# A change to a kernel

A Trainium2 kernel in raw Bass. Each change is traced through the code before it is run; then its result is given, and at the end why.

## The inputs

From the reference program:

~~~python
D_MODEL = 2048
BATCH = 1
SEQ = 256
DEPTH = 1
HEAD_DIM = 128
ATTN_Q_HEADS = 8
ATTN_KV_HEADS = 2
ATTN_GROUP = ATTN_Q_HEADS // ATTN_KV_HEADS
WINDOW = 128
ATTN_BLOCK = 128
ROPE_THETA = 10000.0
RET_HEADS = 8
RET_QK_DIM = 128
RET_V_DIM = 256
RET_CHUNK = 128
PEER_HEADS = 8
PEER_N_KEYS = 128
PEER_N_EXPERTS = PEER_N_KEYS * PEER_N_KEYS
PEER_TOPK = 16
PEER_KEY_DIM = 256
PEER_HALF_DIM = PEER_KEY_DIM // 2
PEER_TOKEN_BLOCK = 128
NORM_EPS = 1e-6
ATTN_Q_W = ATTN_Q_HEADS * HEAD_DIM
ATTN_KV_W = ATTN_KV_HEADS * HEAD_DIM
RET_QK_W = RET_HEADS * RET_QK_DIM
RET_V_W = RET_HEADS * RET_V_DIM
IN_WIDTHS = (ATTN_Q_W, ATTN_KV_W, ATTN_KV_W, RET_QK_W, RET_QK_W, RET_V_W, RET_V_W, D_MODEL, D_MODEL)
IN_WIDTH = ATTN_Q_W + 2 * ATTN_KV_W + 2 * RET_QK_W + 2 * RET_V_W + 2 * D_MODEL
D_MIX = D_MODEL
ATT_HEADS = (D_MIX // 2) // HEAD_DIM
D_ATT = ATT_HEADS * HEAD_DIM
D_RNN = D_MIX - D_ATT
RNN_BLOCKS = 8
RNN_BLOCK = D_RNN // RNN_BLOCKS
CONV_WIDTH = 4
LRU_C = 8.0
def setup_inputs(seed=0):
    out = dict(first_inputs(seed))
    for name, value in second_inputs(seed + 1).items():
        if name != "x":
            out[name + "_2"] = value
    return out
def setup_inputs(seed=0):
    import zlib
    import numpy as np
    out = dict(_drawn_inputs(seed))
    spreads = {}
    factors = {'attn_sinks': 3.276,
     'mix_norm_2': 3.021,
     'b_forget_2': 3.424,
     'q_norm_2': 8.0,
     'k_norm_2': 4.865,
     'b_rec_gate_2': 21.521,
     'b_in_gate_2': 8.0,
     'ple_norm_2': 64.0,
     'ffn_norm_2': 6.499}
    for name, (base, spread) in spreads.items():
        noise = np.random.default_rng([zlib.crc32(name.encode()), seed]).standard_normal(out[name].shape)
        drawn = base * np.exp(spread * noise) if base else spread * noise
        out[name] = __import__('jax').numpy.asarray(drawn.astype(out[name].dtype))
    for name, factor in factors.items():
        out[name] = (out[name] * factor).astype(out[name].dtype)
    return out
~~~

## The kernel

This version passes the check below. Parts that the changes do not touch are left out, as marked.

~~~python
import concourse.bass as bass
from concourse import mybir
from contextlib import ExitStack
P = 128
D = 2048
T2 = 2
KC = D // P
CH = 512
SLOTS = 4
UNIT = 4096
HEADS = 8
HD = 128
EXPERTS = 32
DE = 256
CAP = 64
# ... lines 16 to 24 left out
GATE_A, GATE_R = P1W, P1W + D
Q2, K2, V2, RN2, P2W = 0, 1024, 2048, 3072, 4096
W2_F, W2_RX, W2_RG = 3072, 3080, 4104
DOWN_ROWS = 3
def order_of_units():
    order = [("in", u) for u in range(30)]
    gates = [[("gate", 0, n, which, half) for which in range(2) for half in range(2)] for n in range(4)]
# ... lines 32 to 42 stand in the diff
    return order + [("ple", j) for j in range(8)]
IN1 = [(QA, 1024), (KA, 512), (QR, 1024), (KR, 1024), (VR, 1024), (VR + 1024, 1024), (GR, 1024), (GR + 1024, 1024)]
SETS = 15
# ... lines 46 to 64 stand in the diff
        spare = [3] if 12 <= n < P else [4] if n >= P else []
        ring = [0, 1, 2] + spare
        b = min(ring, key=lambda b: seen.get(b, (-1, 0))[0])
        earlier, count = seen.get(b, (None, 0))
        rows.append((b, earlier, count + 1))
        seen[b] = (n, count + 1)
    return rows
UP_ROWS = rows_of_up()
# ... lines 73 to 80 left out
CHUNK_E = [("rx", 0), ("rx", 1), ("q", 0), ("q", 1), ("k", 0), ("k", 1), ("rg", 0), ("rg", 1),
           ("v", 0), ("v", 1)]
def steps_of_first_block():
    after = {3: [("rope", 0)], 4: [("x1",)], 5: [("rope", 1)], 6: [("tr", QA, QA, 1024)], 7: [("tr", KA, KA, 256)],
             9: [("S", 0), ("S", 1)], 11: [("T", 0), ("T", 1)], 12: [("V", 0), ("V", 1)], 13: [("rope", 2)],
             14: [("rope", 3)], 16: [("tr", QR, QR, 1024)], 18: [("tr", KR, KR, 1024)], 20: [("gains",)]}
# ... lines 87 to 89 left out
def steps_beside_picks():
    pe, act, dve = {}, {}, {}
# ... lines 92 to 103 stand in the diff
        put(pe, x + 3, "keys", 0, c)
        put(act, x + 4, "keys", 0, c)
# ... lines 106 to 114 stand in the diff
    put(dve, x + 2, "rope1", 0)
    put(pe, x + 3, "turn_in1", 0, QA, 6)
# ... lines 117 to 159 left out
        put(act, y + j // 2 * 2 + 1, "turn_ret", j)
    at = y + 4
# ... lines 162 to 171 stand in the diff
            elif name == "att":
                put(dve, x + 1, "weigh", c)
            elif name == "ret":
# ... lines 175 to 184 left out
            else:
                y = x + 2 * (c // 2)
                put(act, y + 1, "query", 1, c)
# ... lines 188 to 191 left out
        if name == "mix":
            put(dve, x + 4, "sum1", 1)
            put(act, x + 5, "root1", 1)
# ... lines 195 to 201 stand in the diff
        put(act, start - 2, "root2", t)
        if t == 1:
# ... lines 204 to 206 left out
            put(pe, start - 3, "route", 0, range(KC))
# ... lines 208 to 212 left out
        put(dve, start - 1, "rstd2", t)
        for i, key in enumerate([key for key in ORDER if key[:2] == ("in2", t)]):
# ... lines 215 to 223 stand in the diff
        put(dve, start + 1 + 3 * hop, "soft2", t)
        for c in range(6):
            put(act, x[c] + hop, "in2", t, c)
        for j in range(2):
            put(pe, x[j] + hop + 1, "turn_rx", t, j)
            put(act, x[j] + 2 * hop + 1, "turn_rx", t, j)
        y = x[1] + 3 * hop + 1
        put(dve, y, "conv", t)
        y += 2
        for g in range(2):
            put(pe, y + g * (1 + hop), "gates2", t, g)
            put(act, y + g * (1 + hop) + hop, "gates2", t, g)
        y += 1 + hop
        put(pe, y + hop + 1, "sums", t)
        put(act, y + 2 * hop + 1, "sums", t)
        put(dve, y + 2 * hop + 1, "sums", t)
        z = y + 2 * hop if t == 0 else start + 10
        put(act, z, "lru1", t)
        put(dve, z + hop, "lru1", t)
        put(act, z + 2 * hop, "lru2", t)
        put(dve, z + 3 * hop, "lru2", t)
        for w in range(2):
            y = x[3 + 2 * w]
            put(dve, y + 2 * hop, "qk1", t, w)
            put(act, y + 3 * hop, "qk", t, w)
            put(dve, y + 4 * hop, "qk2", t, w)
            put(pe, y + 4 * hop + 1, "turn_qk", t, w)
            put(act, y + 5 * hop + 1, "turn_qk", t, w)
        y += 5 * hop + 2
        for c in (6, 7):
            put(act, x[c] + hop, "in2", t, c)
        for j in range(2):
            r = max(y, x[6 + j] + hop + 1)
            put(pe, r, "turn_rg", t, j)
            put(dve, r + hop, "turn_rg", t, j)
        for c in (8, 9):
            put(act, max(x[c] + hop, r + 2 * hop), "in2", t, c)
# ... lines 261 to 273 left out
        else:
            a = max(y, r - 1, x[9] - 2)
            for g in range(2):
# ... lines 277 to 282 left out
                put(act, a + g + 1, "T", n)
# ... lines 284 to 290 stand in the diff
                put(pe, y + 1, "turn3", 1, c)
                put(dve, y, "turn3", 1, c)
                put(pe, y + 2, "route", 1, range(4 * c, 4 * c + 4))
        put(dve, y + 3 * hop, "sum3", t)
        put(act, y + 4 * hop, "root3", t)
        put(dve, y + 5 * hop, "rstd3", t)
    ticks = max(pe) + 1
    return pe, act, dve, fifth, ticks
def two_blocks(nc, A, consts, out):
# ... lines 300 to 305 left out
    with ctx:
# ... lines 307 to 310 left out
        H = sb("H", [P, T2, D])
        XT = sb("XT", [P, T2, D])
        XS = sb("XS", [P, T2, D])
        W = sb("W", [P, SLOTS, UNIT])
# ... lines 315 to 318 left out
        WR = sb("WR", [P, KC, 36])
        WF = sb("WF", [P, KC, 8])
# ... lines 321 to 323 left out
        GP = sb("GP", [P, KC])
# ... lines 325 to 337 left out
        P1 = big[:, 0:2 * P1W].rearrange("p (t n) -> p t n", t=2)
        KDEC = big[:, 15360:16384].rearrange("p (h d) -> p h d", h=8)
        IN = big[:, 18432:18688].rearrange("p (b c) -> p b c", b=2)
        STATE = P1[:, 1, GR:GR + D].rearrange("p (h e) -> p h e", h=8)
# ... lines 342 to 360 left out
        P2 = big[:, 0:12288].rearrange("p (t n) -> p t n", t=2)[:, :, 0:P2W]
# ... lines 362 to 379 left out
        XTE = XS[:, :, :].rearrange("p b (k s) -> p b k s", k=KC)
# ... lines 381 to 438 left out
        bank = [ctx.enter_context(nc.psum_tensor(f"bank{i}", [P, CH], f32)) for i in range(8)]
        w_loaded = [sem(f"w_loaded{s}") for s in range(SLOTS)]
        w_used = sem("w_used")
# ... lines 442 to 462 left out
        mixed, turned1, kept1, sums_ready, root_ready, inverted = (
            sem(n) for n in ("mixed", "turned1", "kept1", "sums_ready", "root_ready", "inverted"))
# ... lines 465 to 497 left out
        gu_loaded = [sem(f"gu_loaded{s}") for s in range(SLOTS)]
# ... lines 499 to 501 left out
        ple_loaded, up_done, out_ready, out_stored = (
# ... lines 503 to 509 stand in the diff
            return D if key[1] == 1 and key[0] in WIDE else 1024 if key[0] in ("in2", "out2") and key[1] == 0 else CH
# ... lines 511 to 517 stand in the diff
            return W[:, half_slot(half, e), :].rearrange("p (g n) -> p g n", g=2)
        def packed(k):
# ... lines 520 to 522 left out
        def down_row(n):
            b = n % DOWN_ROWS
            return W[:, 2 + b // 2, (b % 2) * D:(b % 2 + 1) * D]
        def up_row(n):
            b = UP_ROWS[n][0]
            return (W[:, 3, D:2 * D], XS[:, 0, :], XS[:, 1, :], XT[:, 0, :], XT[:, 1, :])[b]
# ... lines 529 to 544 left out
        def query_out(t, c):
            return bank[4 + (c if t else c % 2)]
# ... lines 547 to 560 left out
        def att(n):
            if n < 2:
                return P1, QA, KA, VA, SM1[:, n, :, :], PT1[:, n:n + 1, :]
            return (P1, QA, KA, VA, SMQ, PTQ) if n < 4 else (P2, Q2, K2, V2, SM, PT)
        @block.sync
        def _(sp):
            w_in, w_ab, w_rb, w_out = A["w_in"][0], A["w_attn_branch"][0], A["w_ret_branch"][0], A["w_out"][0]
            w_q, w2, w_out2, w_pg = A["w_peer_query"][0], A["w_in_2"][0], A["w_out_2"][0], A["w_ple_gate_2"][0]
            col = {"q": Q2, "k": K2, "v": V2, "rx": W2_RX, "rg": W2_RG}
            def rows(w, half, c):
                return w.rearrange("(k p) n -> p k n", p=P)[:, 8 * half:8 * half + 8, ds(c, CH)]
            wide_from = {"gate_a": w_in[:, GATE_A:GATE_A + D], "gate_r": w_in[:, GATE_R:GATE_R + D], "att": w_ab,
                         "ret": w_rb, "mix": w_out, "query": w_q}
# ... lines 574 to 590 stand in the diff
                    return rows(w_in, key[4], (GATE_R if key[3] else GATE_A) + CH * key[2])
                if kind == "att":
                    return rows(w_ab, 0, CH * key[2])
                if kind == "ret":
# ... lines 595 to 602 stand in the diff
                if kind == "out2":
                    return rows(w_out2, key[3], CH * key[2])
                return rows(w_pg, key[1] % 2, CH * (key[1] // 2))
            def load(i):
                if EARLIER[i] is not None:
                    sp.wait_ge(w_used, EARLIER[i] + 1)
                sp.dma_start(slot(i, columns(ORDER[i])), source(ORDER[i])).then_inc(w_loaded[SLOT[i]], 16)
# ... lines 610 to 624 left out
            for i in range(9, INDEX["mix", 0, 0, 0]):
                load(i)
            sp.wait_ge(ret_kept, HEADS)
# ... lines 628 to 643 stand in the diff
            for i in range(INDEX["in2", 1, 1, 0], UG):
                load(i)
# ... lines 646 to 649 left out
            def load_half(half, e, expert):
                to = half_of(half, e)
                loaded = gu_loaded[half_slot(half, e)]
                run = slice(half * D, (half + 1) * D)
# ... lines 654 to 657 left out
            for half in range(2):
                for e in range(2):
                    sp.wait_ge(w_used, UG - 3 + 2 * half + e)
# ... lines 661 to 687 left out
            for j in range(8):
                if j < SLOTS:
                    sp.wait_ge(gu_loaded[SLOT[UG + j]], n_rounds * (32 * PAIRS) + 32)
# ... lines 691 to 697 left out
        def _(pool):
            pool.wait_ge(w_used, 2)
# ... lines 700 to 712 left out
            pool.wait_ge(w_used, 8)
# ... lines 714 to 718 left out
            pool.wait_ge(w_used, INDEX["query", 0, 1, 0])
            pool.wait_ge(merged, 4)
            pool.wait_ge(keys_turned, 2)
            for n in range(PICKS):
# ... lines 723 to 728 left out
                pool.indirect_dma_start(down_row(n), None, down_t, row).then_inc(down_in[n % DOWN_ROWS], 16)
                b, earlier, _ = UP_ROWS[n]
# ... lines 731 to 737 stand in the diff
            n_rounds = pool.value_load(rounds[0:1, 0:1], min_val=1, max_val=MAX_ROUNDS)
# ... lines 739 to 757 left out
        def _(pe):
            turns = 0
            def xt(k, t):
                return XT[:, t, k * P:(k + 1) * P]
            def turn_raw():
                for k in range(KC):
# ... lines 764 to 770 left out
            def unit_in(u):
# ... lines 772 to 774 left out
                pe.wait_ge(w_loaded[SLOT[u]], LANDED[u])
                for k in range(8):
                    if q == 0 and k % 4 == 0:
                        pe.wait_ge(xt_act if k else xt_dve, half + 1)
                    mm = pe.matmul(bank[q % 4][:, :], xt(8 * half + k, 0), slot(u)[:, k, :],
                                   start=half == 0 and k == 0, stop=half == 1 and k == 7)
                mm.then_inc(w_used, 1)
# ... lines 782 to 789 stand in the diff
                    last = pe.transpose(out[:, b * P:(b + 1) * P], src[:, b * P:(b + 1) * P], ident)
                return last
            def gate_unit(n, which, half):
# ... lines 793 to 797 left out
                unit(("gate", 0, n, which, half), gate_out(gi)[:, :], lambda k: xt(8 * half + k, 0), half == 0, half == 1)
            def att_unit(n):
# ... lines 800 to 805 left out
                unit(("att", 0, n), bank[branch_bank(n)][:, :], lambda k: P1[:, 0, QA + k * P:QA + (k + 1) * P], True, True)
            def ret_unit(n, half):
                unit(("ret", 0, n, half), bank[branch_bank(n) + 1][:, :],
# ... lines 809 to 812 left out
            def bank_free(name, c):
# ... lines 814 to 818 left out
                elif name in ("gate_r", "att"):
                    pe.wait_ge(gate_kept, 8 + 4 * (name == "att") + c + 1)
                elif name == "ret":
                    pe.wait_ge(weighed, c + 1)
                elif name == "mix":
                    pe.wait_ge(merged_kept, 4 + c + 1)
# ... lines 825 to 845 stand in the diff
                if half == 0 and c < 2:
# ... lines 847 to 851 left out
                unit(("mix", 0, c, half), mix_out(0, c)[:, :],
                     lambda k: P1[:, 0, GR + (8 * half + k) * P:GR + (8 * half + k + 1) * P], half == 0, half == 1)
            def turn1(t, c):
                pe.wait_ge(mixed, 4 * t + c + 1)
                if t == 0 and c >= 2:
                    pe.wait_ge(kept1, c - 1)
                elif t == 0:
# ... lines 859 to 873 stand in the diff
                    pe.wait_ge(qt_kept, c)
                elif t == 0:
                    pe.wait_ge(kept1, 4)
# ... lines 877 to 887 left out
            def route(t, ks):
                for k in ks:
                    mm = pe.matmul(bank[4 if t == 0 else 6][:, 0:36], xt(k, t), WR[:, k, :], start=k == 0, stop=k == KC - 1)
                if ks[-1] == KC - 1:
                    mm.then_inc(routed, 1)
            def turn(src, n):
# ... lines 894 to 899 left out
                for c in range(0, n, CH):
# ... lines 901 to 905 left out
                    last.then_inc(turned, 1)
# ... lines 907 to 913 stand in the diff
                    if j == 0 and g == 0:
# ... lines 915 to 917 left out
                    for k in range(ks):
                        mm = pe.matmul(bank[4 + c][:, :], xt(ks * j + k, 1), slot(i, width)[:, k, c * CH:(c + 1) * CH],
                                       start=j == 0 and k == 0, stop=ks * j + k == KC - 1)
                mm.then_inc(w_used, 1)
# ... lines 922 to 969 left out
            def scores(n):
                nonlocal scored_so_far
                buf, cq, ck, _, _, _ = att(n)
# ... lines 973 to 1003 left out
            def turn_probs(n):
                _, _, _, _, sm, _ = att(n)
# ... lines 1006 to 1013 left out
            def values(n):
                buf, _, _, cv, _, pt = att(n)
# ... lines 1016 to 1112 left out
            turn(GR, D)
# ... lines 1114 to 1130 left out
            for c in range(1, 4):
                mix_unit(c, 0)
                turn1(0, c - 1)
# ... lines 1134 to 1141 stand in the diff
                pe.wait_ge(x2_ready, t + 1)
                if t == 1:
                    pe.wait_ge(out2_added, 4)
                    pe.wait_ge(attn_kept, 6)
                turn_four(bank[c], H[:, t, c * CH:(c + 1) * CH]).then_inc(turned2, 1)
            def paired_unit(key, lhs, first, last):
# ... lines 1148 to 1165 stand in the diff
                        pe.wait_ge(out2_added, 2)
# ... lines 1167 to 1175 stand in the diff
                elif c >= 2 and half == 0:
                    pe.wait_ge(in2_kept, 10 + c - 1)
                unit(("in2", 1, c, half), bank[c % 2][:, :], lambda k: xt(8 * half + k, 1), half == 0, half == 1)
            def out2_unit(c, half):
# ... lines 1180 to 1187 left out
                at = RN2 if half else Q2
                unit(("out2", 1, c, half), out2_out(1, c)[:, :], lambda k: P2[:, 1, at + k * P:at + (k + 1) * P],
                     half == 1, half == 0)
            def forget_gate(t):
                pe.wait_ge(kept2, 4 * t + 4)
                for k in range(KC):
                    mm = pe.matmul(bank[2][:, 0:8], xt(k, t), WF[:, k, :], start=k == 0, stop=k == KC - 1)
                mm.then_inc(fl_done, 1)
            def turn_rx(t, j):
# ... lines 1197 to 1199 left out
                at = RN2 + j * CH
                turn_four(bank[3 - j], P2[:, t, at:at + CH]).then_inc(rx_turned, 1)
# ... lines 1202 to 1220 left out
            def turn_qk(t, w):
# ... lines 1222 to 1224 left out
                for j in range(2):
# ... lines 1226 to 1228 left out
                    turn_four(bank[2 + j], P2[:, t, at:at + CH]).then_inc(qk_turned, 1)
            def turn_rg(t, j):
                pe.wait_ge(in2_kept, 10 * t + 7 + j)
                pe.wait_ge(qk_kept, 4 * t + 3 + j)
                at = RN2 + j * CH
                turn_four(bank[2 + j], P2[:, t, at:at + CH]).then_inc(rg_turned, 1)
# ... lines 1235 to 1244 left out
            for n in range(TICKS):
                if n < PICKS:
                    if n == P:
                        pe.wait_ge(s_kept, 8)
                    b, _, count = UP_ROWS[n]
                    pe.wait_ge(up_in[b], 16 * count)
# ... lines 1251 to 1255 left out
                for kind, *what in BESIDE_PE.get(n, ()):
                    if kind in WIDE and what[0] == 1:
# ... lines 1258 to 1272 left out
                    elif kind == "query":
                        query_unit(*what[1:])
# ... lines 1275 to 1282 left out
                    elif kind == "out2":
# ... lines 1284 to 1304 left out
                    elif kind == "route":
                        t, ks = what
                        pe.wait_ge(kept3, 4 * t + ks[-1] // 4 + 1)
                        if t == 1 and ks[0] == 0:
                            pe.wait_ge(probs_kept, 8)
                        route(t, ks)
# ... lines 1311 to 1323 left out
            for k in range(KC):
# ... lines 1325 to 1340 left out
            with pe.Fori(0, n_rounds) as r:
                with pe.Fori(0, PAIRS // 2) as i:
                    for p in range(2):
# ... lines 1344 to 1346 left out
                        for half in range(2):
                            for e in range(2):
                                pe.wait_ge(gu_loaded[half_slot(half, e)], r * (32 * PAIRS) + i * 64 + 32 * (p + 1))
                            for k in range(8):
                                for e in range(2):
                                    lo, hi = e * CAP, (e + 1) * CAP
                                    mm = pe.matmul(bank[2][lo:hi, :], XTE[:, p, 8 * half + k, lo:hi], moving(half, e, k),
# ... lines 1354 to 1368 left out
                        for n in range(4):
                            for f in range(2):
                                for e in range(2):
                                    lo, hi = e * CAP, (e + 1) * CAP
                                    mm = pe.matmul(bank[4 + n][lo:hi, :], HIDT[:, p, f, lo:hi], WD[:, e, f, n * CH:(n + 1) * CH],
# ... lines 1374 to 1387 left out
            for n in range(4):
# ... lines 1389 to 1397 left out
                for j in range(2):
                    u = UG + 2 * n + j
                    pe.wait_ge(w_loaded[SLOT[u]], LANDED[u])
                    for t in range(T2):
                        for k in range(8):
                            if n == 0 and t == 0:
                                pe.wait_ge(xt_dve if k % 2 else xt_act, 4 + (8 * j + k) // 2 + 1)
                            mm = pe.matmul(bank[2 * (n % 2) + t][:, :], xt(8 * j + k, t), slot(u)[:, k, :],
                                           start=j == 0 and k == 0, stop=j == 1 and k == 7)
                    mm.then_inc(w_used, 1)
        @block.scalar
        def _(act):
            def root_mean_square(ready, value, done):
# ... lines 1411 to 1414 left out
                act.activation(rms, ss, ACT.Sqrt, scale=1.0 / D, bias=eps).then_inc(done, 1)
            def keep_norm(which):
                for k in range(0, KC, 2):
# ... lines 1418 to 1427 left out
            def first_root(t):
                act.activation(XS[:, 1, :], H[:, t, :], ACT.Square, accum_out=ss[:, t:t + 1])
                act.drain()
                act.activation(rms[:, t:t + 1], ss[:, t:t + 1], ACT.Sqrt, scale=1.0 / D, bias=eps).then_inc(rms_ready, 1)
# ... lines 1432 to 1435 left out
            def root(ready, value, t, done):
                act.wait_ge(ready, value)
                act.activation(rms[:, t:t + 1], ss[:, t:t + 1], ACT.Sqrt, scale=1.0 / D, bias=eps).then_inc(done, 1)
            def square_tile(ready, t, done):
                act.wait_ge(ready, t + 1)
                act.drain()
                act.activation(P2[:, t, 0:D], H[:, t, :], ACT.Square, accum_out=ss[:, t:t + 1])
                act.drain()
                act.activation(rms[:, t:t + 1], ss[:, t:t + 1], ACT.Sqrt, scale=1.0 / D, bias=eps).then_inc(done, 1)
# ... lines 1445 to 1452 left out
            def keep_in1_turned(m, dst, b):
                act.wait_ge(turned, TURNS + m + 1)
                w = 256 if m == 2 else CH
# ... lines 1456 to 1462 stand in the diff
                    act.wait_ge(ret_out, HEADS + 4 * (g - 5))
                for c in range(width // CH):
# ... lines 1465 to 1471 left out
            def exps(n):
                _, _, _, _, sm, _ = att(n)
                _, _, nk = group(n)
# ... lines 1475 to 1482 left out
            def keep_probs(n):
                _, _, _, _, _, pt = att(n)
                _, _, nk = group(n)
# ... lines 1486 to 1498 left out
            def keep_scaled(t):
# ... lines 1500 to 1503 left out
                act.activation(XS[:, t, :].rearrange("p (k d) -> p k d", k=KC), H[:, t, :].rearrange("p (d k) -> p k d", k=KC),
                               ACT.Copy, scale=rstd[:, t:t + 1]).then_inc(xs_ready, 1)
            def keep_attended(n):
                buf, cq, _, _, _, _ = att(n)
                h0, t, _ = group(n)
# ... lines 1509 to 1516 left out
            for u in range(30):
                if u % 2:
                    c = u // 2
                    act.wait_ge(w_used, u + 1)
# ... lines 1521 to 1539 left out
            def keep_gate(n, which):
                act.wait_ge(w_used, INDEX["gate", 0, n, which, 1] + 1)
# ... lines 1542 to 1549 left out
            def keep_merged(t, n):
                act.wait_ge(merged_turned, 4 * t + n + 1)
                act.activation(P1[:, t, GR + n * CH:GR + (n + 1) * CH], bank[4 + n if t else branch_bank(n) + 1][:, :],
# ... lines 1553 to 1559 stand in the diff
                    act.wait_ge(query_turned, 4 * t + c - 1)
                act.activation(QN[:, c % 2, :], query_out(t, c)[:, :], ACT.Copy).then_inc(query_kept, 1)
# ... lines 1562 to 1571 left out
            def keep_keys(half):
                act.wait_ge(keys_turned, half + 1)
                if half == 0:
                    act.wait_ge(w_used, INDEX["ret", 0, 3, 1] + 1)
# ... lines 1576 to 1583 left out
            keep_turned(QR, D)
# ... lines 1585 to 1602 left out
            def gate_exps(g):
                act.wait_ge(best_ready, g + 1)
                gates = gate_all[:, g // 4, (g % 4) * BATCH:(g % 4 + 1) * BATCH]
# ... lines 1606 to 1612 stand in the diff
                if name == "v":
                    act.wait_ge(rnn_kept, 2 * t + 2)
                at = {"q": Q2, "k": K2, "v": V2, "rx": RN2, "rg": RN2}[name] + j * CH
                act.activation(P2[:, t, at:at + CH], bank[c % 2][:, :], ACT.Gelu_apprx_tanh if name == "rg" else ACT.Copy,
                               scale=rstd[:, t:t + 1]).then_inc(in2_kept, 1)
            gate_exps(0)
            for n in range(TICKS):
# ... lines 1620 to 1636 left out
                for kind, *what in BESIDE_ACT.get(n, ()):
# ... lines 1638 to 1657 left out
                    elif kind == "query":
# ... lines 1659 to 1706 left out
                    elif kind == "turn_qk":
                        t, w = what
                        for j in range(2):
                            at = w * 1024 + j * CH
                            act.wait_ge(qk_turned, 4 * t + 2 * w + j + 1)
                            act.activation(P2[:, t, at:at + CH], bank[2 + j][:, :], ACT.Copy).then_inc(qk_kept, 1)
# ... lines 1713 to 1732 left out
            for k in range(0, KC, 2):
# ... lines 1734 to 1752 left out
            for n in range(4):
                act.wait_ge(w_used, UG + 2 * n + 2)
# ... lines 1755 to 1760 left out
        def _(dve):
            TT, TS, STT = dve.tensor_tensor, dve.tensor_scalar, dve.scalar_tensor_tensor
            def scale_turned(which):
                for k in range(1, KC, 2):
# ... lines 1765 to 1779 left out
            def rope(t, at, heads):
# ... lines 1781 to 1783 left out
                spare = XSf[:, 0:1024] if t == 0 else P1[:, 1, VR + 1024:VR + D]
# ... lines 1785 to 1810 left out
            def prepare(n):
                _, _, _, _, sm, _ = att(n)
# ... lines 1813 to 1836 left out
            def normalize(n):
                _, _, _, _, sm, _ = att(n)
                _, _, nk = group(n)
# ... lines 1840 to 1869 left out
            def norm_ret():
# ... lines 1871 to 1880 left out
                TT(g, P1[:, 1, VR:VR + D], g, ALU.mult).then_inc(ret_ready, 1)
# ... lines 1882 to 1919 left out
            TT(P1[:, 0, GR:GR + D], P1[:, 0, VR:VR + D], P1[:, 0, GR:GR + D], ALU.mult).then_inc(ret_ready, 1)
            def merge(n):
                dve.wait_ge(w_used, INDEX["ret", 0, n, 1] + 1)
# ... lines 1923 to 1930 left out
            def weigh(c):
                dve.wait_ge(*wide_done("att", c))
# ... lines 1933 to 1935 left out
            def merge_wide(c):
                dve.wait_ge(*wide_done("ret", c))
# ... lines 1938 to 1942 left out
            def add_mix(t, c):
                if t == 0:
                    dve.wait_ge(w_used, INDEX["mix", 0, c, 1] + 1)
# ... lines 1946 to 1949 left out
            def keep1(t, c):
                dve.wait_ge(turned1, 4 * t + c + 1)
                scale_four(XT[:, t, c * CH:(c + 1) * CH], turn_out(t, c), 1, c).then_inc(kept1, 1)
# ... lines 1953 to 1968 left out
            def choose(g):
# ... lines 1970 to 1972 left out
                for half in range(2):
                    lo = 8 * half
                    for h, q in blocks:
                        dve.max(TV[:, h, q, lo:lo + 8], S[t][:, 2 * (h0 + h) + q, :])
                    yield
                    dve.drain()
                    for h, q in blocks:
                        dve.max_index(TIU[:, h, q, lo:lo + 8], TV[:, h, q, lo:lo + 8], S[t][:, 2 * (h0 + h) + q, :])
# ... lines 1981 to 1994 left out
                for half in range(2):
                    lo = 8 * half
                    for h in range(2):
                        dve.max(BV[:, h, lo:lo + 8], CAND[:, h, :])
                    yield
                    dve.drain()
                    for h in range(2):
                        dve.max_index(PU[:, 0, h, lo:lo + 8], BV[:, h, lo:lo + 8], CAND[:, h, :])
# ... lines 2003 to 2016 left out
                places = iota[:, 0:16].unsqueeze(1).unsqueeze(1).to_broadcast([P, 2, 16, 16])
                hot = HOT
                for q in range(2):
                    TT(hot, PF[:, q, :, :].unsqueeze(3).to_broadcast([P, 2, 16, 16]), places, ALU.is_equal)
# ... lines 2021 to 2133 left out
            def qk1(t, w):
                dve.wait_ge(in2_kept, 10 * t + 4 + 2 * w)
                x = P2[:, t, w * 1024:(w + 1) * 1024]
# ... lines 2137 to 2140 left out
            def qk2(t, w):
# ... lines 2142 to 2147 left out
                x = P2[:, t, w * 1024:(w + 1) * 1024].rearrange("p (h d) -> p h d", d=HD)
# ... lines 2149 to 2151 left out
            for _ in choose(0):
                pass
            coming = iter(())
            for n in range(TICKS):
# ... lines 2156 to 2169 left out
                for kind, *what in BESIDE_DVE.get(n, ()):
# ... lines 2171 to 2221 left out
                    elif kind == "turn_rg":
                        t, j = what
                        dve.wait_ge(rg_turned, 2 * t + j + 1)
                        TT(P2[:, t, RN2 + j * CH:RN2 + (j + 1) * CH].rearrange("p (b s) -> p b s", b=4),
# ... lines 2226 to 2228 left out
                        prepare(*what)
                    elif kind == "P":
# ... lines 2231 to 2237 stand in the diff
                        t, c = what
                        dve.wait_ge(turned3, 4 * t + c + 1)
# ... lines 2240 to 2339 left out
            for k in range(1, KC, 2):
# ... lines 2341 to 2424 left out
INPUTS = ["x", "attn_norm", "w_in", "attn_sinks", "w_attn_branch", "w_ret_branch", "w_out", "ffn_norm",
# ... lines 2426 to 2430 left out
def kernel(**inputs):
# ... lines 2432 to 2442 left out
    out = nc.dram_tensor("out", (1, 2 * P, D), mybir.dt.float32, kind="ExternalOutput").ap()
# ... lines 2444 to 2446 left out
~~~

## The check

Each version is built for the chip and then run in the instruction-level simulator with its race detector on. The run must end, and the outputs must be finite and agree with the reference within bounds. A version can fail by a data race, a semaphore race, a deadlock, NaN or inf, wrong values, a read of memory that it has not written, or a refusal by the build. The simulator fills memory that was never written with NaN and refuses most reads of bytes that still belong to an earlier tile.

## Change 1, to the kernel above

~~~diff
--- before.py
+++ after.py
@@ -32,11 +32,11 @@
     branch = [[("att", 0, n)] + [("ret", 0, n, half) for half in range(2)] for n in range(4)]
     order += gates[0] + gates[1] + branch[0] + gates[2] + branch[1] + gates[3] + branch[2] + branch[3]
     order += [("mix", 0, c, half) for c in range(4) for half in range(2)]
-    order += [("query", 0, c, half) for c in range(4) for half in range(2)]
-    order += [("in1", 1, g, j) for g in range(8) for j in range(2 if g == 1 else 4)]
+    order += [("query", 0, c, j) for c in range(4) for j in range(4 if c else 2)]
+    order += [("in1", 1, g, j) for g in range(8) for j in range(4 if g == 1 else 8)]
     for name in WIDE:
-        order += [(name, 1, j) for j in range(4 if name == "att" else 8)]
-    order += [("in2", 0, g, j) for g in range(5) for j in range(4)]
+        order += [(name, 1, j) for j in range(8 if name == "att" else 16)]
+    order += [("in2", 0, g, j) for g in range(5) for j in range(8)]
     order += OUT2[0]
     order += [("in2", 1, c, half) for c in range(10) for half in range(2)]
     order += OUT2[1]
@@ -46,19 +46,26 @@
 IN1_SETS = [SETS + sum(width // CH for _, width in IN1[:g]) for g in range(9)]
 TURNS = 11
 WIDE = ("gate_a", "gate_r", "att", "ret", "mix", "query")
-OUT2 = [[("out2", 0, g, j) for g in range(2) for j in (2, 3, 0, 1)],
+OUT2 = [[("out2", 0, g, j) for g in range(2) for j in (4, 5, 6, 7, 0, 1, 2, 3)],
         [("out2", 1, c, half) for half in (1, 0) for c in range(4)]]
 ORDER = order_of_units()
 INDEX = {key: i for i, key in enumerate(ORDER)}
-TWO_SLOTS, FOUR_AGAIN = INDEX["query", 0, 1, 0], INDEX["in2", 1, 0, 0]
+HALVES, WHOLE_AGAIN = INDEX["query", 0, 1, 0], INDEX["in2", 1, 0, 0]
 UG = INDEX["ple", 0]
-SLOT, LANDED, EARLIER = [], [], []
-for _i in range(len(ORDER)):
-    _slot = _i % SLOTS if _i < TWO_SLOTS else (_i - TWO_SLOTS) % 2 if _i < FOUR_AGAIN else (_i - FOUR_AGAIN) % SLOTS
-    _before = [j for j in range(_i) if SLOT[j] == _slot]
-    EARLIER.append(_before[-1] if _before else None)
-    SLOT.append(_slot)
-    LANDED.append(16 * (len(_before) + 1))
+def places_of_units():
+    places, landed, earlier, signals = [], [], [], [0] * SLOTS
+    for i in range(len(ORDER)):
+        half = HALVES <= i < WHOLE_AGAIN
+        s = (i - HALVES if half else i - WHOLE_AGAIN if i >= WHOLE_AGAIN else i) % SLOTS
+        lo, hi = (2048 * s, 2048 * (s + 1)) if half else (UNIT * s, UNIT * (s + 1))
+        there = [j for j in range(i) if places[j][1] < hi and lo < places[j][2]]
+        signals[s] += 16
+        places.append((s, lo, hi))
+        landed.append(signals[s])
+        earlier.append(there[-1] if there else None)
+    return places, landed, earlier
+PLACES, LANDED, EARLIER = places_of_units()
+SLOT = [place[0] for place in PLACES]
 def rows_of_up():
     rows, seen = [], {}
     for n in range(PICKS):
@@ -92,12 +99,12 @@
     def put(table, tick, *step):
         table.setdefault(tick, []).append(step)
     when = {}
-    for i in range(4):
-        key = ("query", 0, 2 + i // 2, i % 2)
-        when[key] = int(i * 2.3)
+    for i in range(8):
+        key = ("query", 0, 2 + i // 4, i % 4)
+        when[key] = int(i * 1.15)
         put(pe, when[key], *key)
     for c in (2, 3):
-        x = when["query", 0, c, 1]
+        x = when["query", 0, c, 3]
         put(act, x + 1, "query", 0, c)
         put(pe, x + 2, "turn_query", 0, c)
         put(act, x + 3, "turn_query", 0, c)
@@ -106,9 +113,9 @@
     at = x + 4
     last = []
     for i, key in enumerate([key for key in ORDER if key[:2] == ("in1", 1)]):
-        when[key] = at + i if i < 6 else int(at + 6 + (i - 6) * 1.25)
+        when[key] = at + i // 2 if i < 12 else int(at + 6 + (i - 12) * 0.625)
         put(pe, when[key], *key)
-        if i + 1 in (4, 6, 10, 14, 18, 22, 26, 30):
+        if i + 1 in (8, 12, 20, 28, 36, 44, 52, 60):
             last.append(when[key])
     x = last[0]
     put(act, x + 1, "in1", 0)
@@ -162,10 +169,10 @@
     for name in WIDE:
         units = [key for key in ORDER if key[:2] == (name, 1)]
         for i, key in enumerate(units):
-            when[key] = int(at + i * 1.1)
+            when[key] = int(at + i * 0.55)
             put(pe, when[key], *key)
         x = when[units[-1]]
-        at = max(at + len(units) * 1.1, x + 2)
+        at = max(at + len(units) * 0.55, x + 2)
         for c in range(4):
             if name in ("gate_a", "gate_r"):
                 put(act, x + 1, "gate", 1, WIDE.index(name), c)
@@ -195,7 +202,7 @@
             put(dve, x + 6, "rstd1", 1)
     fifth = x + 5
     for t in range(T2):
-        start, pace, hop = (134, 4, 1) if t == 0 else (261, 1, 0)
+        start, pace, hop = (134, 2, 1) if t == 0 else (261, 1, 0)
         put(dve, start - 5, "sum", t)
         put(act, start - 4, "final", t)
         put(dve, start - 3, "final", t)
@@ -215,9 +222,9 @@
             when[key] = start + i * pace
             put(pe, start + i * pace, *key)
         for i, key in enumerate(OUT2[t]):
-            when[key] = start + (20 + i) * pace
+            when[key] = start + ((20 if t else 40) + i) * pace
             put(pe, when[key], *key)
-        x = {c: when["in2", 1, c, 1] if t else when["in2", 0, c // 2, 3] for c in range(10)}
+        x = {c: when["in2", 1, c, 1] if t else when["in2", 0, c // 2, 7] for c in range(10)}
         put(pe, start + 1, "forget", t)
         put(dve, start + 1 + hop, "soft1", t)
         put(act, start + 1 + 2 * hop, "soft", t)
@@ -284,7 +291,7 @@
                 put(pe, a + g + 2, "V", n)
                 put(act, a + g + 2, "V", n)
         for c in range(4):
-            y = when["out2", 1, c, 0] if t else when["out2", 0, c // 2, 1]
+            y = when["out2", 1, c, 0] if t else when["out2", 0, c // 2, 3]
             put(dve, y + hop, "out2", t, c)
             put(act, y + 2 * hop, "squares3", t, c)
             if t == 1:
@@ -503,7 +510,11 @@
             sem(n) for n in ("ple_loaded", "up_done", "out_ready", "out_stored"))
         block = ctx.enter_context(nc.Block())
         def slot(i, n=CH):
-            return W[:, SLOT[i], :].rearrange("p (k n) -> p k n", n=n)
+            _, lo, hi = PLACES[i]
+            return W[:, :, :].rearrange("p s n -> p (s n)")[:, lo:hi].rearrange("p (k n) -> p k n", n=n)
+        def depth(key):
+            _, lo, hi = PLACES[INDEX[key]]
+            return (hi - lo) // columns(key)
         def columns(key):
             if key[0] == "in1":
                 return IN1[key[2]][1]
@@ -511,7 +522,7 @@
         def wide_done(name, c):
             if c < 3:
                 return wide_chunk, 3 * WIDE.index(name) + c + 1
-            return w_used, INDEX[name, 1, 3 if name == "att" else 7] + 1
+            return w_used, INDEX[name, 1, 7 if name == "att" else 15] + 1
         def half_slot(half, e):
             return 2 * half + e
         def half_of(half, e):
@@ -574,17 +585,20 @@
             def source(key):
                 kind, t = key[0:2]
                 if kind == "in1":
-                    at, width = IN1[key[2]]
-                    ks = 4096 // width
-                    return w_in.rearrange("(k p) n -> p k n", p=P)[:, ks * key[3]:ks * key[3] + ks, at:at + width]
-                if t == 1 and kind in WIDE:
-                    return wide_from[kind].rearrange("(k p) n -> p k n", p=P)[:, 2 * key[2]:2 * key[2] + 2, :]
-                if t == 0 and kind == "in2":
-                    at = col[CHUNK_E[2 * key[2]][0]]
-                    return w2.rearrange("(k p) n -> p k n", p=P)[:, 4 * key[3]:4 * key[3] + 4, at:at + 1024]
-                if t == 0 and kind == "out2":
-                    at = 1024 * key[2]
-                    return w_out2.rearrange("(k p) n -> p k n", p=P)[:, 4 * key[3]:4 * key[3] + 4, at:at + 1024]
+                    w, at = w_in, IN1[key[2]][0]
+                elif t == 1 and kind in WIDE:
+                    w, at = wide_from[kind], 0
+                elif kind == "query":
+                    w, at = w_q, CH * key[2]
+                elif t == 0 and kind == "in2":
+                    w, at = w2, col[CHUNK_E[2 * key[2]][0]]
+                elif t == 0 and kind == "out2":
+                    w, at = w_out2, 1024 * key[2]
+                else:
+                    w, at = None, 0
+                if w is not None:
+                    n, ks = columns(key), depth(key)
+                    return w.rearrange("(k p) n -> p k n", p=P)[:, ks * key[-1]:ks * key[-1] + ks, at:at + n]
                 if kind == "in":
                     return rows(w_in, key[1] % 2, CH * (key[1] // 2))
                 if kind == "gate":
@@ -595,8 +609,6 @@
                     return rows(w_rb, key[3], CH * key[2])
                 if kind == "mix":
                     return rows(w_out, key[3], CH * key[2])
-                if kind == "query":
-                    return rows(w_q, key[3], CH * key[2])
                 if kind == "in2":
                     name, n = CHUNK_E[key[2]]
                     return rows(w2, key[3], col[name] + CH * n)
@@ -628,16 +640,16 @@
             sp.dma_start(HN[0], A["ffn_norm"].to_broadcast([P, D])).then_inc(grow_loaded, 16)
             for i in range(INDEX["mix", 0, 0, 0], INDEX["query", 1, 0]):
                 load(i)
-            sp.wait_ge(w_used, INDEX["ret", 1, 7] + 1)
+            sp.wait_ge(w_used, INDEX["ret", 1, 15] + 1)
             sp.dma_start(HN[1], A["ffn_norm"].to_broadcast([P, D])).then_inc(grow_loaded, 16)
-            for i in range(INDEX["query", 1, 0], INDEX["in2", 0, 0, 2]):
+            for i in range(INDEX["query", 1, 0], INDEX["in2", 0, 0, 4]):
                 load(i)
             sp.wait_ge(peer_scored, 8)
             sp.dma_start(WREC, A["w_rec_gate_2"][0].rearrange("b i j -> i b j")).then_inc(lru_loaded, 16)
             sp.dma_start(WING, A["w_in_gate_2"][0].rearrange("b i j -> i b j")).then_inc(lru_loaded, 16)
             sp.wait_ge(dotted, P)
             sp.dma_start(GROW, A["final_norm"].unsqueeze(0).to_broadcast([P, D])).then_inc(grow_loaded, 16)
-            for i in range(INDEX["in2", 0, 0, 2], INDEX["in2", 1, 1, 0]):
+            for i in range(INDEX["in2", 0, 0, 4], INDEX["in2", 1, 1, 0]):
                 load(i)
             sp.wait_ge(dotted, PICKS)
             sp.wait_ge(added, PICKS)
@@ -731,7 +743,7 @@
                 if earlier is not None:
                     pool.wait_ge(added, earlier + 1)
                 elif b >= 3:
-                    pool.wait_ge(w_used, INDEX[("query", 1, 7) if b == 4 else ("query", 0, 3, 1)] + 1)
+                    pool.wait_ge(w_used, INDEX[("query", 1, 15) if b == 4 else ("query", 0, 3, 3)] + 1)
                 pool.sem_inc(gathers, 1)
                 pool.indirect_dma_start(up_row(n), None, up_t, row).then_inc(up_in[b], 16)
             pool.wait_ge(rounds_ready, 1)
@@ -782,8 +794,9 @@
             def unit(key, out, lhs, first, last):
                 i = INDEX[key]
                 pe.wait_ge(w_loaded[SLOT[i]], LANDED[i])
-                for k in range(8):
-                    mm = pe.matmul(out, lhs(k), slot(i)[:, k, :], start=first and k == 0, stop=last and k == 7)
+                ks = depth(key)
+                for k in range(ks):
+                    mm = pe.matmul(out, lhs(k), slot(i)[:, k, :], start=first and k == 0, stop=last and k == ks - 1)
                 mm.then_inc(w_used, 1)
             def turn_four(out, src):
                 for b in range(4):
@@ -825,21 +838,19 @@
                 else:
                     pe.wait_ge(kept1, 4 + c + 1)
             def wide_unit(name, j):
-                i, count = INDEX[name, 1, j], 4 if name == "att" else 8
+                i, count = INDEX[name, 1, j], 8 if name == "att" else 16
                 first, last = j == 0, j == count - 1
                 at = {"att": QA, "ret": QR, "mix": GR}.get(name)
                 pe.wait_ge(w_loaded[SLOT[i]], LANDED[i])
                 if first and name in ("mix", "query"):
                     for c in range(3):
                         bank_free(name, c)
-                w = slot(i, D)
-                for c, k in [(c, k) for c in range(4) for k in range(2)] if first or last else [(c, k) for k in range(2) for c in range(4)]:
-                    if first and k == 0:
+                lhs = xt(j, 1) if at is None else P1[:, 1, at + j * P:at + (j + 1) * P]
+                for c in range(4):
+                    if first:
                         bank_free(name, c)
-                    b = 2 * j + k
-                    lhs = xt(b, 1) if at is None else P1[:, 1, at + b * P:at + (b + 1) * P]
-                    mm = pe.matmul(bank[4 + c][:, :], lhs, w[:, k, c * CH:(c + 1) * CH], start=first and k == 0, stop=last and k == 1)
-                    if last and k == 1 and c < 3:
+                    mm = pe.matmul(bank[4 + c][:, :], lhs, slot(i, D)[:, 0, c * CH:(c + 1) * CH], start=first, stop=last)
+                    if last and c < 3:
                         mm.then_inc(wide_chunk, 1)
                 mm.then_inc(w_used, 1)
             def mix_unit(c, half):
@@ -859,15 +870,16 @@
                     pe.wait_ge(merged, 4)
                     pe.wait_ge(merged_kept, 4)
                 turn_four(turn_out(t, c), H[:, t, c * CH:(c + 1) * CH]).then_inc(turned1, 1)
-            def query_unit(c, half):
-                if half == 0 and c >= 2:
+            def query_unit(c, j):
+                if j == 0 and c >= 2:
                     pe.wait_ge(query_kept, c - 1)
-                elif half == 0:
+                elif j == 0:
                     pe.wait_ge(mixed, 4)
                     pe.wait_ge(merged_kept, 4)
                 if c == 0:
-                    pe.wait_ge(kept1, 2 + 2 * half)
-                unit(("query", 0, c, half), query_out(0, c)[:, :], lambda k: xt(8 * half + k, 0), half == 0, half == 1)
+                    pe.wait_ge(kept1, 2 + 2 * j)
+                ks = 4 if c else 8
+                unit(("query", 0, c, j), query_out(0, c)[:, :], lambda k: xt(ks * j + k, 0), j == 0, ks * j + ks == KC)
             def turn_query(t, c):
                 pe.wait_ge(query_kept, 4 * t + c + 1)
                 if t == 0 and c:
@@ -907,7 +919,7 @@
                     turns += 1
             def in1_unit(g, j):
                 at, width = IN1[g]
-                ks = 4096 // width
+                ks = depth(("in1", 1, g, j))
                 i = INDEX["in1", 1, g, j]
                 pe.wait_ge(w_loaded[SLOT[i]], LANDED[i])
                 for c in range(width // CH):
@@ -1134,8 +1146,8 @@
                 mix_unit(c, 1)
             turn1(0, 3)
             for c in range(2):
-                query_unit(c, 0)
-                query_unit(c, 1)
+                for j in range(4 if c else 2):
+                    query_unit(c, j)
                 turn_query(0, c)
                 key_scores(0, c)
             def turn2(t, c):
@@ -1148,18 +1160,18 @@
                 i = INDEX[key]
                 pe.wait_ge(w_loaded[SLOT[i]], LANDED[i])
                 for c in range(2):
-                    for k in range(4):
+                    for k in range(2):
                         mm = pe.matmul(bank[c][:, :], lhs(k), slot(i, 1024)[:, k, c * CH:(c + 1) * CH],
-                                       start=first and k == 0, stop=last and k == 3)
+                                       start=first and k == 0, stop=last and k == 1)
                 mm.then_inc(w_used, 1)
             def in2_pair(g, j):
                 if g == 0:
                     pe.wait_ge(kept2, 4)
                 elif j == 0:
                     pe.wait_ge(in2_kept, 2 * g)
-                paired_unit(("in2", 0, g, j), lambda k: xt(4 * j + k, 0), j == 0, j == 3)
+                paired_unit(("in2", 0, g, j), lambda k: xt(2 * j + k, 0), j == 0, j == 7)
             def out2_pair(g, j):
-                if j == 2:
+                if j == 4:
                     if g == 0:
                         pe.wait_ge(in2_kept, 10)
                     else:
@@ -1167,9 +1179,8 @@
                     pe.wait_ge(rnn_kept, 2)
                 elif j == 0:
                     pe.wait_ge(attn_kept, 6)
-                at = RN2 if j >= 2 else Q2
-                paired_unit(("out2", 0, g, j), lambda k: P2[:, 0, at + (4 * (j % 2) + k) * P:at + (4 * (j % 2) + k + 1) * P],
-                            j == 2, j == 1)
+                at = (RN2 if j >= 4 else Q2) + 2 * (j % 4) * P
+                paired_unit(("out2", 0, g, j), lambda k: P2[:, 0, at + k * P:at + (k + 1) * P], j == 4, j == 3)
             def in2_unit(c, half):
                 if c == 0:
                     pe.wait_ge(kept2, 6 + 2 * half)
@@ -1456,7 +1467,7 @@
                 act.activation(P1[:, 1, dst:dst + w], bank[b][:, 0:w], ACT.Copy).then_inc(turn_kept, 1)
             def keep_in1(g):
                 at, width = IN1[g]
-                act.wait_ge(w_used, INDEX["in1", 1, g, 1 if g == 1 else 3] + 1)
+                act.wait_ge(w_used, INDEX["in1", 1, g, 3 if g == 1 else 7] + 1)
                 if g == 5:
                     act.wait_ge(roped, 8)
                 if g >= 6:
@@ -1553,7 +1564,7 @@
                                ACT.Copy).then_inc(merged_kept, 1)
             def keep_query(t, c):
                 if t == 0:
-                    act.wait_ge(w_used, INDEX["query", 0, c, 1] + 1)
+                    act.wait_ge(w_used, INDEX["query", 0, c, 3 if c else 1] + 1)
                 else:
                     act.wait_ge(*wide_done("query", c))
                 if 4 * t + c >= 2:
@@ -1606,7 +1617,7 @@
                 act.activation(gates, gates, ACT.Exp).then_inc(gate_exp, 1)
             def keep_in2(t, c):
                 name, j = CHUNK_E[c]
-                act.wait_ge(w_used, INDEX[("in2", 1, c, 1) if t else ("in2", 0, c // 2, 3)] + 1)
+                act.wait_ge(w_used, INDEX[("in2", 1, c, 1) if t else ("in2", 0, c // 2, 7)] + 1)
                 act.wait_ge(inverted, norm_count(2, t))
                 if name == "rg":
                     act.wait_ge(rx_turned, 2 * t + j + 1)
@@ -2231,7 +2242,7 @@
                         normalize(*what)
                     elif kind == "out2":
                         t, c = what
-                        dve.wait_ge(w_used, INDEX[("out2", 1, c, 0) if t else ("out2", 0, c // 2, 1)] + 1)
+                        dve.wait_ge(w_used, INDEX[("out2", 1, c, 0) if t else ("out2", 0, c // 2, 3)] + 1)
                         h = H[:, t, c * CH:(c + 1) * CH]
                         TT(h, out2_out(t, c)[:, :], h, ALU.add).then_inc(out2_added, 1)
                     elif kind == "turn3":
~~~

### Trace

1. Inventory of the diff, in order.
- `order_of_units`: query c≥1 becomes 4 units, in1 becomes 8 (4 for g=1), wide becomes 16 (8 for att), in2 t=0 becomes 8.
- `OUT2[0]` has j 4..7 then 0..3. `places_of_units` replaces SLOT/LANDED/EARLIER and sets the W columns and the `w_loaded[s]` counts.
- `steps_beside_picks`: ticks of query, in1 and wide; `pace` 2; out2 offset 40; last-unit keys.
- `slot`, new `depth`, `wide_done`, `source`.
- Sync ranges (`ret 1 15`, `in2 0 0 4`) and the pool wait on the last query units.
- PE: `unit`, `wide_unit`, `query_unit`, `in1_unit`, pairs.
- ACT and DVE: `w_used` thresholds.

2. Unit numbers. "in" gives 0..29, gates 16 units, att/ret 12 units: 58 in all. mix is 58..65, query c=0 is 66 and 67, so HALVES = 68. Halves: query 12, in1 7·8+4 = 60, wide 5·16+8 = 88, in2 40, out2 16, total 216. WHOLE_AGAIN = 284. Both 68 and 216 are divisible by 4.

3. Do the pieces cover the weights? A half place is 2048 columns. `depth` gives 4 for query c≥1 (4 units × 4 = 16), 2 for width 1024 (8 × 2), 4 for width 512 (4 × 4), and 1 for wide D (16 × 1). Units 66 and 67 keep 4096 columns, depth 8, two units, matching `ks = 4 if c else 8`. For att, 8 units of 1 cover the 1024 rows. `source` takes `ks * key[-1]` with the same depth. All rows match.

4. out2 t=0: j=4 reads weight rows 8, 9 and P2 at `RN2 + 0`; j=7 reads rows 14, 15 at RN2+6·P; j=0 reads rows 0, 1 at Q2. `j == 4` starts and `j == 3` stops, and j=3 is last in the list. The accumulation groups are whole.

5. `wide_unit`: for j=0, `bank_free(name, c)` precedes each of the four matmuls with `start=first`; for j=15 chunks 0..2 add to `wide_chunk`, chunk 3 to `w_used`. That is three plus one per name, as `wide_done` expects with 15 (7 for att). Each chunk has its own bank 4+c, so no `start` clears a neighbour's bits.

6. Consumers' thresholds: in1 3/7, query `3 if c else 1`, in2 7, out2 3, each the last unit of its group. Tick order: int(i·1.15) and the in1 and wide formulas do not decrease, so PE takes the units in ORDER order and `w_used` counts them. in2 spans 40·2 = 80 ticks, as 20·4 did. The sync gate before `in2 0 0 4` waits for `dotted` P; that unit stands at tick 134+8 = 142, after pick 128. No cycle shows there.

7. Bytes of W in the halves phase: first trips.
- Unit 68: s=0, [0,2048), overlaps whole slot 0, last user 64, wait `w_used` ≥ 65.
- Unit 69: s=1, [2048,4096), also whole slot 0, earlier = 64, wait ≥ 65.
- Unit 70: s=2, [4096,6144), whole slot 1, earlier = 65, wait ≥ 66.
- Unit 71: s=3, [6144,8192), earlier = 65, wait ≥ 66.
- Unit 72: s=0, earlier = 68, wait ≥ 69.
Each overwritten range has been read by then, because `w_used` rides on the last matmul of the unit. Bytes are safe, and picks keep whole slots 2 and 3 after `w_used` ≥ 68.

8. Are the semaphores as safe as the bytes? The byte region of unit 69 belonged to slot 0, yet its DMA does `.then_inc(w_loaded[SLOT[i]], 16)` with SLOT 1. The previous DMA on `w_loaded[1]` is unit 65 (mix 0 3 1), in whole slot 1. Seventeen whole units use each slot, so LANDED[65] = 272 and LANDED[69] = 288.
The sync engine's only gate for 69 is `sp.wait_ge(w_used, EARLIER[i] + 1)`, that is ≥ 65: units 0..64 consumed. It says nothing about 65. At that moment PE may sit at `pe.wait_ge(w_loaded[1], 272)` with the DMA of 65 still in flight. Sync then issues 69, whose sixteen increments can lift the count from 256 towards 272 in place of those of 65.

9. Could something else order them? Sync runs one contiguous loop, `range(INDEX["mix", 0, 0, 0], INDEX["query", 1, 0])`, with no wait on `w_loaded` inside `load`. Gate 68 also waits only for 65. Sharing the sync queue does not help: the Trainium skill's DMA page states that completion is not FIFO per issuing engine, and that two DMAs in flight on one semaphore let the later one's completions fill the earlier one's wait. No printed line closes this.

10. The sibling cases. Unit 70 increments `w_loaded[2]`, previous user 66, gate `w_used` ≥ 66, which covers 65 only: PE's wait for 66 at 272 is exposed likewise. Unit 71 increments `w_loaded[3]`, previous user 67, same gate ≥ 66: exposed. Unit 68 on `w_loaded[0]` has previous user 64, consumed under its gate: closed. In the version before, 69 went to slot 1 with earlier 65, so place and semaphore had the same predecessor; the split of slot number from place is new here.

11. Middle and end of the phase. Unit 73: s=1, earlier 69, same semaphore, so ordered. Unit 284: s=0, [0,4096), latest overlap 281, gate 282, covers 280 on `w_loaded[0]`. Unit 285: overlaps 282 and 283, gate 284, covers 281. Unit 286 has its own gate from 66, but sync has already passed ≥ 284, which covers 282; 287 is covered too. Only the entry to the halves is faulty.

12. Weighing. Shapes, coverage, banks and byte reuse hold as far as the printed lines go; the unprinted PE dispatch of wide units cannot be judged. The fault met first is at units 65..67 against 69..71: waits of 272 on `w_loaded[1..3]` that increments of two unordered DMAs can meet. The missing order exists on every schedule, although the values may come out right if 65 to 67 have landed early. The resulting early read of W would be a consequence of the same wait. The forecast is a semaphore race, the remaining doubt being whether the detector treats DMAs of one queue as ordered.

Verdict before the run: it fails with a semaphore race (chance of passing: 22 in 100).

### Result

The version failed with a semaphore race.

~~~text
SemaphoreRace: SP (I-197) increments semaphore 101:w_loaded1 from 272 to 288 and is not ordered after PE (I-4536)'s wait for it >= 272, which can be met by SP (I-189) (incremented it to 272) and also by this update: on hardware the wait may pass after either.
~~~

## Trying a fix

Steps 8 and 10 found this fault. I-189 is unit 65's load, I-197 is unit 69's, and the reported wait for 272 on `w_loaded1` is PE's for 65. A load must also wait for its semaphore's previous unit, which covers 70 and 71 too.

~~~diff
--- before.py
+++ after.py
@@ -59,5 +59,5 @@
         s = (i - HALVES if half else i - WHOLE_AGAIN if i >= WHOLE_AGAIN else i) % SLOTS
         lo, hi = (2048 * s, 2048 * (s + 1)) if half else (UNIT * s, UNIT * (s + 1))
-        there = [j for j in range(i) if places[j][1] < hi and lo < places[j][2]]
+        there = [j for j in range(i) if places[j][0] == s or places[j][1] < hi and lo < places[j][2]]
         signals[s] += 16
         places.append((s, lo, hi))
~~~

Units 69, 70 and 71 now wait for `w_used` of 66, 67 and 68, so PE has passed each wait for 272 first. Units 66 and 67 are issued earlier, so no cycle arises. Byte gates stay at least as strong, and the counts do not change. The remaining risk is a hidden fault: the wide units end several ticks later, and the pick at 128 waits for `("query", 1, 15)`, while some tick lines are left out. Chance of passing: 78 in 100.

The patched version passed the check.

The run confirms that the gates of 66, 67 and 68 for units 69 to 71 end the race and build no cycle; the feared wait at pick 128 did not block, and the patched version was not run on a chip. The patch cures the fault. Those three loads wait for more units than their bytes need. The later end of the wide units rests partly on left-out tick lines.

## Why change 1 failed

The deciding rule is in the message and in the Trainium skill's DMA page: two DMAs in flight must not share a semaphore that is waited on between them. A chip would be exposed too: that page reports stale reads when a later DMA's early engine completions fill an earlier wait. This kernel on a chip: not run.

Before the change slot number and bytes coincided, so one gate protected both.

The trace in hindsight. The forecast made before the first run was right, and by the real cause. Step 8 decided it, and step 9 closed the escape through queue order.

The counts of step 2 and the gates of step 7 hold when recounted.

The result settles the doubt of step 12 for this pair: the detector does not take the increments of these two SP DMAs on one semaphore as ordered by their queue. Step 10's pairs on `w_loaded[2]` and `w_loaded[3]` are not named by the message; the patched version closes them with the same line, through gates of 67 and 68. Step 12 left the PE dispatch of wide units open as unprinted, and the passing run shows no fault there.

To carry over. When a buffer is cut into places that no longer match the semaphore numbering, check each DMA's gate twice: against the last reader of its bytes, and against the previous DMA on the same semaphore, above all at the first units after the change of layout. The second check is met when the new DMA is ordered after the wait for the previous DMA, or after the increments which that wait counts.
